# A change to a kernel

A Trainium2 kernel in raw Bass. Each change is traced through the code before it is run; then its result is given, and at the end why.

## The inputs

From the reference program:

~~~python
D_MODEL = 1024
BATCH = 1
SEQ = 1024
DEPTH = 1
HEAD_DIM = 64
ATTN_HEADS = 8
ATTN_W = ATTN_HEADS * HEAD_DIM
CONV_W = 256
MEM_HEADS = 4
MEM_W = MEM_HEADS * HEAD_DIM
MIX_W = ATTN_W + CONV_W + MEM_W
N_MEM = 256
DILATED_PATTERNS = ((128, 1), (512, 4), (2048, 16))
ROPE_THETA = 500000.0
ROT_DIM = HEAD_DIM // 4
CONV_K = 31
FFN_CONV_K = 3
D_FF = 2816
IN_COLS = 3 * ATTN_W + 2 * CONV_W + MEM_W
SPLITS = (ATTN_W, 2 * ATTN_W, 3 * ATTN_W, 3 * ATTN_W + 2 * CONV_W)
NORM_EPS = 1e-6
NEG_INF = -1e30
GRID_W = 64
CTX_LEN = 256
ROPE_THETA_2 = 10000.0
F32 = jnp.float32
A_HEADS = 4
A_QK = HEAD_DIM
A_V = 2 * HEAD_DIM
A_QBLOCK = 128
B_HEADS = 4
B_DK = HEAD_DIM // 2
B_DV = HEAD_DIM
B_GATE_RANK = 16
B_GATE_TAU = 16.0
B_CHUNK = 64
C_HEADS = 4
C_DH = HEAD_DIM
NA_ROWS = 8
NA_COLS = 16
A_WIDTH = A_HEADS * A_V
B_WIDTH = B_HEADS * B_DV
C_WIDTH = C_HEADS * C_DH
MIX_WIDTH = A_WIDTH + B_WIDTH + C_WIDTH
IN_WIDTH = sum(IN_SIZES)
N_GROUPS = 4
EXPERTS_PER_GROUP = 8
TOP_K = 2
def setup_inputs(seed=0):
    out = dict(first_inputs(seed))
    for name, value in second_inputs(seed + 1).items():
        if name != "x":
            out[name + "_2"] = value
    return out
def setup_inputs(seed=0):
    import zlib
    import numpy as np
    out = dict(_drawn_inputs(seed))
    spreads = {}
    factors = {'mix_norm_g': 5.757,
     'mem_norm_g': 8.0,
     'q_norm_g': 8.0,
     'k_norm_g': 8.0,
     'mq_norm_g': 8.0,
     'mk_norm_g': 8.0,
     'conv_dw_b': 4.134,
     'conv_ln_g': 5.199,
     'conv_ln_b': 6.263,
     'ffn_norm_g': 3.53,
     'ffn_dw_b': 3.458,
     'b_mod_2': 2.802,
     'norm1_g_2': 8.0,
     'norm2_g_2': 5.651,
     'diff_lambda_2': 4.728,
     'diff_sub_g_2': 43.133,
     'gla_w_decay_2': 3.892,
     'gla_b_decay_2': 8.0,
     'gla_norm_g_2': 8.0,
     'na_rel_bias_2': 64.0,
     'b_router_group_2': 8.0,
     'b_router_expert_2': 27.761,
     'final_g_2': 8.823}
    for name, (base, spread) in spreads.items():
        noise = np.random.default_rng([zlib.crc32(name.encode()), seed]).standard_normal(out[name].shape)
        drawn = base * np.exp(spread * noise) if base else spread * noise
        out[name] = jnp.asarray(drawn.astype(out[name].dtype))
    for name, factor in factors.items():
        out[name] = (out[name] * factor).astype(out[name].dtype)
    return out
~~~

## The kernel

This version passes the check below. Parts that the changes do not touch are left out, as marked.

~~~python
from contextlib import ExitStack
import numpy as np
import concourse.bass as bass
from concourse import mybir
F32 = mybir.dt.float32
I32 = mybir.dt.int32
U32 = mybir.dt.uint32
U8 = mybir.dt.uint8
ACT = mybir.ActivationFunctionType
ALU = mybir.AluOpType
AX = mybir.AxisListType
P = 128
T = 1024
# ... lines 14 to 16 left out
NCTX = 256
FF = 2816
KF = FF // P
BANK = 512
EPS = 1e-6
NEG = -1e30
SCALE = 64.0 ** -0.5
class Phase:
    def __init__(self, nc, tag):
        self.nc, self.tag, self.ctx, self.sems = nc, tag, ExitStack(), []
# ... lines 27 to 32 left out
    def sb(self, name, shape, dt=F32):
        return self.ctx.enter_context(self.nc.sbuf_tensor(f"{self.tag}_{name}", shape, dt))
    def ps(self, name, shape, dt=F32):
        return self.ctx.enter_context(self.nc.psum_tensor(f"{self.tag}_{name}", shape, dt))
    def sem(self, name):
        self.sems.append(self.nc.alloc_semaphore(f"{self.tag}_{name}"))
        return self.sems[-1]
class Steps:
    def __init__(self, eng, sem):
        self.eng, self.sem, self.n, self.i, self.k = eng, sem, 0, None, 0
# ... lines 43 to 47 left out
    def done(self, ins):
        ins.then_inc(self.sem, 1)
        if self.i is None:
            self.n += 1
            self.eng.wait_ge(self.sem, self.n)
        else:
            self.k += 1
            self.eng.wait_ge(self.sem, self.i * self.per + (self.n + self.k))
def chunks(n, size=BANK):
    return [(a, min(size, n - a)) for a in range(0, n, size)]
# ... lines 58 to 62 left out
    def __init__(self, nc, sb, tag, w_dram, K, count, first=0):
        self.dram, self.K, self.count, self.first = w_dram, K, count, first
        self.R = 4 if K <= KD else 2
# ... lines 66 to 70 left out
    def start(self, sp):
        for u in range(min(self.R, self.count)):
            self.load(sp, 0, u)
class Loads:
    def __init__(self, copies, weights=None):
        self.copies, self.weights = copies, weights
    def start(self, sp):
        if self.weights:
            self.weights.start(sp)
        for dst, src, sem in self.copies:
            sp.dma_start(dst, src).then_inc(sem, 16)
def head_norm(nc, tag, cst, x, gain, blk=64, eps_rows=None, gate=None, ahead=None):
    tiles = x.shape[1]
    per = P // blk
    window = cst[f"window{blk}"]
    at_ = (window.shape[1] - per) // 2
    with Phase(nc, tag) as ph:
        sq = ph.sb("sq", [P, 2, T])
        rows = ph.sb("rows", [P, tiles, TT, per])
# ... lines 90 to 98 left out
        with nc.Block() as block:
            if ahead:
                @block.sync
                def _(sp):
                    ahead.start(sp)
# ... lines 104 to 139 left out
            def _(dve):
# ... lines 141 to 149 left out
                def widen(i):
                    dve.wait_ge(rooted, i + 1)
                    V.reciprocal(flat(rows, i), flat(rows, i)).then_inc(inverted, 1)
# ... lines 153 to 155 left out
                    V.tensor_copy(wide[:, i % 2, :].rearrange("p (t h n) -> p t h n", t=TT, h=per), rows[:, i].unsqueeze(
                        3).broadcast_to([P, TT, per, blk])).then_inc(widened, 1)
# ... lines 158 to 169 left out
                    if i:
                        widen(i - 1)
                    if i >= 2:
                        finish(i - 2)
# ... lines 174 to 191 stand in the diff
        groups = [[(u, x) for u in range(2) for x in range(seen)]]
    else:
        groups = [[(u, x) for x in range(a, min(a + 4, seen))] for u in range(2) for a in range(0, seen, 4)]
    ng = len(groups)
    heads = 1 if diff is not None else 2
    with Phase(nc, tag) as ph:
        if scratch is None:
            prob = ph.sb("prob", [P, NP, 2, NS])
        else:
# ... lines 201 to 207 stand in the diff
        mixing = ph.sb("mixing", [P, I, 2])
        if packed:
            s_ps = ph.ps("s_ps", [P, 5, BANK])[:].rearrange("p a n -> p (a n)").rearrange("p (s u n) -> p s u n", s=1, u=2)
        else:
            s_ps = ph.ps("s_ps", [P, SB, 2, wide])
        x_ps = ph.ps("x_ps", [P, 3 if packed else 4, BANK])
# ... lines 214 to 260 stand in the diff
                            pe.wait_ge(half_done, i + 1)
                        mm = nc.tensor.matmul(s_ps[:, i % SB, u, o:o + w], q[r, m, t * P:(t + 1) * P],
                                              keys[s][0][r, m, a:a + w], start=True, stop=True)
                        if packed and u == 0 and o == T:
                            mm.then_inc(half_done, 1)
                    mm.then_inc(s_ready, 1)
                def turn(i):
                    for g, group in enumerate(groups):
                        j = i * ng + g
                        if g == 0 or (diff is None and group[0][0] != groups[g - 1][0][0]):
                            pe.wait_ge(d_ready, i + 1 if diff is not None else 2 * i + group[-1][0] + 1)
                        if j >= 2:
                            pe.wait_ge(t_free, j - 1)
# ... lines 274 to 276 left out
                        mm.then_inc(t_ready, 1)
                def values(j, part=0, of=1):
                    m = j // 2
                    if part == 0:
# ... lines 281 to 303 stand in the diff
                scores(1)
                for i in range(I):
                    if i + 2 < I:
                        scores(i + 2)
                    if PT == 2 and i >= 4:
                        values(i // 4 - 1, i % 4, 4)
                        turn(i)
                        continue
                    if i % 4 == 0 and i:
                        values(i // 4 - 1)
                    turn(i)
# ... lines 315 to 323 stand in the diff
                    nc.scalar.activation(p, p, ACT.Exp, bias=negm[:, i, u:u + 1], scale=-1.0,
                                         accum_out=den[:, i, u:u + 1]).then_inc(p_ready, 1)
                def keep(i, g):
                    t, j = i % tiles, i * ng + g
# ... lines 328 to 346 stand in the diff
                    for g in range(ng):
                        keep(i, g)
            @block.vector
            def _(dve):
                st = Steps(dve, step)
                V = nc.vector
                def top(i, u):
                    m, t = i // tiles, i % tiles
                    if u == 0:
                        dve.wait_ge(s_ready, i + 1)
                        if i >= NP:
# ... lines 358 to 368 stand in the diff
                    if diff is None:
                        for u in range(2):
                            dve.wait_ge(p_ready, 2 * i + u + 1)
                            st.done(V.reciprocal(mixing[:, i, u:u + 1], den[:, i, u:u + 1]))
                            V.tensor_scalar(prob[:, a, u, :], prob[:, a, u, :], mixing[:, i, u:u + 1], None,
                                            ALU.mult).then_inc(d_ready, 1)
                    else:
                        dve.wait_ge(p_ready, 2 * i + 2)
# ... lines 377 to 379 left out
                        V.scalar_tensor_tensor(out=prob[:, a, 0, :], in0=prob[:, a, 1, :], scalar=mixing[:, i, 1:2],
                                               in1=prob[:, a, 0, :], op0=ALU.mult, op1=ALU.add).then_inc(d_ready, 1)
                def result(j):
                    dve.wait_ge(o_ready, j + 1)
                    V.tensor_copy(out[:, j // 2, j % 2 * BANK:j % 2 * BANK + BANK], o_banks[j % PO]).then_inc(o_free, 1)
# ... lines 385 to 397 left out
def dilated_attention(nc, cst, pairs, q, k, v, vc, vc_in, bias, bias_in):
    out = q
    tiles = T // P
    I = pairs * tiles
    NP, PT = 3, 2
    parts = ([("class", c, x) for x in range(2) for c in range(4)] + [("near", t, t % tiles) for t in range(5)])
    with Phase(nc, "a1") as ph:
        prob = ph.sb("prob", [P, NP, 2, 4 * P])
        probT = ph.sb("probT", [P, PT, 2, 4, 4 * P])
        ends = ph.sb("ends", [P, pairs, P])
        negm, den, mixing = (ph.sb(s, [P, I, 2]) for s in ("negm", "den", "mixing"))
        s_ps = ph.ps("s_ps", [P, 2, 2, BANK])
        t_ps = ph.ps("t_ps", [P, 2, BANK])
        o_ps = ph.ps("o_ps", [P, 2, BANK])
        joined, s_ready, max_ready, p_ready, scaled = (ph.sem(s) for s in (
            "joined", "s_ready", "max_ready", "p_ready", "scaled"))
        t_ready, t_free, o_ready, o_free, step = (ph.sem(s) for s in ("t_ready", "t_free", "o_ready", "o_free", "step"))
# ... lines 415 to 419 left out
        with nc.Block() as block:
# ... lines 421 to 486 left out
                def exps(i, u):
                    act.wait_ge(max_ready, 2 * i + u + 1)
                    p = prob[:, i % NP, u, :]
                    nc.scalar.activation(p, p, ACT.Exp, bias=negm[:, i, u:u + 1], scale=-1.0,
                                         accum_out=den[:, i, u:u + 1]).then_inc(p_ready, 1)
                def keep(i, u):
                    if i % 4 == 0 and i // 4 >= PT and u == 0:
                        act.wait_ge(o_ready, i // 4 - PT + 1)
                    act.wait_ge(t_ready, 2 * i + u + 1)
                    nc.scalar.activation(probT[:, i // 4 % PT, u, i % 4, :], t_ps[:, u, :], ACT.Copy).then_inc(t_free, 1)
# ... lines 497 to 507 left out
            def _(dve):
# ... lines 509 to 523 left out
                def scale(i):
                    for u in range(2):
                        dve.wait_ge(p_ready, 2 * i + u + 1)
                        st.done(V.reciprocal(mixing[:, i, u:u + 1], den[:, i, u:u + 1]))
                        p = prob[:, i % NP, u, :]
                        V.tensor_scalar(p, p, mixing[:, i, u:u + 1], None, ALU.mult).then_inc(scaled, 1)
                def result(j):
                    m, half = j // 2, j % 2
                    dve.wait_ge(o_ready, j + 1)
# ... lines 533 to 540 left out
                    ins.then_inc(o_free, 1)
                dve.wait_ge(bias_in, 16)
# ... lines 543 to 545 left out
                for i in range(I):
                    scale(i)
                    if i + 2 < I:
                        top(i + 2, 0)
                        top(i + 2, 1)
# ... lines 551 to 579 stand in the diff
    tiles = [("p", c) for c in order] + [("km", 0), ("km", 1), ("vm", 0), ("vm", 1)] + [("v", t) for t in range(TT)]
    J = {name: j for j, name in enumerate(tiles)}
    wide_items = ["rstd", "mean", "q0", "mrstd", "var", "q1", "q2", "q3", "k0", "k1", "k2", "k3", "m0", "m1", "km"]
    S_no = {name: j for j, name in enumerate(wide_items)}
# ... lines 584 to 586 left out
    with Phase(nc, tag) as ph:
        R = 3
# ... lines 589 to 601 left out
        heads = ph.sb("heads", [40, 8, 64])
        cos, sin = ph.sb("cos", [P, T]), ph.sb("sin", [P, T])
        acc = ph.ps("acc", [P, 2, T])
        S = ph.ps("S", [P, T])
        M = ph.ps("M", [P, T])
        posi = proj[:, 10, :].bitcast(I32)
        ang, turns, red = proj[:, 11, :], proj[:, 12, :], proj[:, 13, :]
        window, most = cst["window64"], 18
# ... lines 610 to 617 left out
        x_squared, sum_added, scaled, tile_done, dve_kept, act_kept, S_ready, S_free, M_ready, M_free = (ph.sem(s) for s in (
            "x_squared", "sum_added", "scaled", "tile_done", "dve_kept", "act_kept", "S_ready", "S_free", "M_ready", "M_free"))
# ... lines 620 to 622 left out
        squared, summed, rooted, inverted, heads_ready, step = (ph.sem(s) for s in (
            "squared", "summed", "rooted", "inverted", "heads_ready", "step"))
# ... lines 625 to 919 left out
                def keep(j):
                    kind, c = tiles[j]
                    dve.wait_ge(tile_done, j + 1)
                    if kind == "p":
                        V.tensor_tensor(proj[:, c, :], acc[:, j % 2, :], rstd[:], ALU.mult).then_inc(dve_kept, 1)
                    else:
                        V.tensor_tensor(km[:, c, :], acc[:, j % 2, 0:NMEM], mrstd[:], ALU.mult).then_inc(dve_kept, 1)
# ... lines 927 to 1000 left out
                    ins = V.tensor_copy(heads[g:g + 8], cst["ident"][g:g + 8, g:g + 8].unsqueeze(2).broadcast_to([8, 8, 64]))
# ... lines 1002 to 1004 left out
                V.tensor_tensor(diag[:], cst["ident"].unsqueeze(1).broadcast_to([P, TT, P]),
                                tok[:].unsqueeze(2).broadcast_to([P, TT, P]), ALU.mult).then_inc(tok_ready, 1)
# ... lines 1007 to 1037 left out
                V.tensor_tensor(diag[:, 0:2, :], cst["ident"].unsqueeze(1).broadcast_to([P, 2, P]),
                                mtok[:].unsqueeze(2).broadcast_to([P, 2, P]), ALU.mult).then_inc(mtok_ready, 1)
# ... lines 1040 to 1085 left out
        low = V[:, KF * P:KF * P + 4 * T].rearrange("p (k t) -> p k t", k=4)
# ... lines 1087 to 1108 left out
        done, dve_kept, act_kept, scaled, squared, sum_added, tok_ready, tok_inverted, rstd_ready, step = (ph.sem(s) for s in (
            "done", "dve_kept", "act_kept", "scaled", "squared", "sum_added", "tok_ready", "tok_inverted", "rstd_ready", "step"))
# ... lines 1111 to 1118 left out
        def slot(x):
            return ring[:, pos[x] % 4, :]
# ... lines 1121 to 1264 left out
                V_.tensor_tensor(diag, cst["ident"].unsqueeze(1).broadcast_to([P, TT, P]),
                                 tok[:].unsqueeze(2).broadcast_to([P, TT, P]), ALU.mult).then_inc(tok_inverted, 1)
# ... lines 1267 to 1329 left out
    pairs = [(10, 11), (0, 1), (2, 3), (4, 5), (12, 13), (14, 15), (6, 16)]
    M = len(pairs)
    order = [8, 9] + [c for pair in pairs for c in pair] + [LOW]
    rows = [(0, t) for t in range(TR)] + [(1, t) for t in (TT, TT + 1)] + [(1, t) for t in range(TT)]
# ... lines 1334 to 1343 left out
    def place(c):
        return {8: 0, 9: 1, LOW: 0}[c] if c in (8, 9, LOW) else next(
            2 * ((m + 1) % 2) + pair.index(c) for m, pair in enumerate(pairs) if c in pair)
# ... lines 1347 to 1350 left out
        early = ph.sb("early", [P, 4, T])
# ... lines 1352 to 1364 left out
        spare = hidden[:, KF - 1, BANK:T]
# ... lines 1366 to 1374 left out
        d_ready = [down_ready, ph.sem("d_ready1")]
# ... lines 1376 to 1380 left out
        done, dve_kept, act_kept, c_done, multiplied, summed, squared, sum_added, step = (ph.sem(s) for s in (
            "done", "dve_kept", "act_kept", "c_done", "multiplied", "summed", "squared", "sum_added", "step"))
        prod_done, sum_kept, tsum_ready, wsum_ready = (ph.sem(s) for s in ("prod_done", "sum_kept", "tsum_ready", "wsum_ready"))
        tok_ready, tok_root, tok_inverted, spread, scaled, normed = (ph.sem(s) for s in (
            "tok_ready", "tok_root", "tok_inverted", "spread", "scaled", "normed"))
# ... lines 1386 to 1691 left out
                    V_.tensor_tensor(diag[:, 4 * x:4 * x + 4, :], cst["ident"].unsqueeze(1).broadcast_to([P, 4, P]),
                                     t.unsqueeze(2).broadcast_to([P, 4, P]), ALU.mult).then_inc(tok_inverted, 1)
# ... lines 1694 to 1760 left out
                    def of(j):
                        dve.wait_ge(prod_done, pos["s", m, j] + 1)
                        return bank(("s", m, j))
# ... lines 1764 to 1773 left out
                def turn(y):
                    c = turned[y]
                    dve.wait_ge(swapped[y % 2], 16 * 8 * (y // 2 + 1))
                    V_.tensor_tensor(pr[:, c, :], pr[:, c, :], cos, ALU.mult)
                    st.done(V_.tensor_tensor(partner[:, y % 2, :], partner[:, y % 2, :], sin, ALU.mult))
                    st.done(V_.tensor_tensor(pr[:, c, :], pr[:, c, :], partner[:, y % 2, :], ALU.add))
                    dve.sem_inc(swap_free, 1)
# ... lines 1781 to 1785 left out
                V_.tensor_tensor(cdiag, cst["ident"].unsqueeze(1).broadcast_to([P, 2, P]),
                                 ctok[:].unsqueeze(2).broadcast_to([P, 2, P]), ALU.mult).then_inc(tok_inverted, 1)
# ... lines 1788 to 1804 left out
        step, prod_ready, sum_ready, exp_ready, ready = (ph.sem(s) for s in (
            "step", "prod_ready", "sum_ready", "exp_ready", "ready"))
        with nc.Block() as block:
            @block.scalar
            def _(act):
                act.wait_ge(sum_ready, 1)
                nc.scalar.activation(lam[:], sum_ps[:], ACT.Exp).then_inc(exp_ready, 1)
            @block.tensor
            def _(pe):
                pe.wait_ge(prod_ready, 1)
                nc.tensor.matmul(sum_ps[:], cst["ones"], lam[:], start=True, stop=True).then_inc(sum_ready, 1)
# ... lines 1816 to 1821 left out
                nc.vector.tensor_scalar(sub_g, vecs["sub_g"], 0.8, None, ALU.mult)
# ... lines 1823 to 1830 left out
TT = T // P
# ... lines 1832 to 1839 left out
    C = T // P
    N = len(GLA_HALVES)
    chunk = "p (c t) -> p c t"
    q, k, kc = pr[:, 14, :], pr[:, 6, :], pc[:, 6, :]
    low, low_c = pr[:, 7, :], pc[:, 7, :]
# ... lines 1845 to 1849 left out
        pairs = [V[:, x * 2 * T:(x + 1) * 2 * T].rearrange("p (a t) -> p a t", a=2) for x in range(3)]
# ... lines 1851 to 1856 left out
        S = ph.sb("S", [P, 2, C, 4 * 64])
# ... lines 1858 to 1861 left out
        ps = ph.ps("ps", [P, 8, BANK])
# ... lines 1863 to 1869 left out
        place = (0, 1, 2, 3, 0, 2, 3, 0)
# ... lines 1871 to 1874 left out
        z_ready, read, log_ready, step, own = (ph.sem(s) for s in ("z_ready", "read", "log_ready", "step", "own"))
        scaled, args, powers, weighed, keys_ready, turned, kT_ready, decays, qe_ready = (ph.sem(s) for s in (
            "scaled", "args", "powers", "weighed", "keys_ready", "turned", "kT_ready", "decays", "qe_ready"))
# ... lines 1878 to 2375 left out
            def _(pool):
                pool.wait_ge(ids_kept, 1)
                for u in range(NR):
                    pool.wait_ge(row_stored[u], 16 * len(range(u, TT, NR)))
                pool.indirect_dma_start(xb[0:BR, 0, :], None, h2_dram,
                                        bass.IndirectOffsetOnAxis(ap=r["ids"][0:BR, 0:1], axis=0)).then_inc(x_ready[0], 16)
# ... lines 2382 to 2567 left out
                def turn(i, u):
                    pe.wait_ge(x_ready[u], i * 16 + 16)
                    pe.wait_ge(xT_ready, i * 2 + (u + 1))
                    for k in range(KD):
                        mm = nc.tensor.transpose(x_ps[:, k, 0:BR], xb[0:BR, u, k * P:(k + 1) * P], cst["ident"][0:BR, 0:BR])
                    mm.then_inc(turned, 1)
# ... lines 2574 to 2700 left out
def combine(nc, tag, cst, r, y_dram, h, out):
    NF, NX, NS = 3, 3, 4
    with Phase(nc, tag) as ph:
# ... lines 2704 to 2714 left out
        with nc.Block() as block:
            @block.gpsimd
            def _(pool):
                for t in range(TT):
                    if t >= NF:
                        pool.wait_ge(mixed, t - NF + 1)
                    for a in range(2):
                        pool.indirect_dma_start(f[:, t % NF, a, :], None, y_dram,
                                                bass.IndirectOffsetOnAxis(ap=r["slot"][:, a, t:t + 1], axis=0)
                                                ).then_inc(got[t % NF], 16)
# ... lines 2725 to 2775 left out
            def _(act):
                for t in range(TT):
                    act.wait_ge(mixed, t + 1)
                    nc.scalar.activation(sq[:], x[:, t % NX, :], ACT.Square, accum_out=ss[:, t:t + 1]).then_inc(squared, 1)
                    act.wait_ge(squared, t + 1)
                    nc.scalar.activation(rms[:, t:t + 1], ss[:, t:t + 1], ACT.Sqrt, bias=cst["eps"],
                                         scale=1.0 / D).then_inc(rooted, 1)
            @block.sync
            def _(sp):
                for t in range(TT):
                    sp.wait_ge(finished, t + 1)
                    sp.dma_start(out[t * P:(t + 1) * P, :], x[:, t % NX, :]).then_inc(stored[t % NX], 16)
                for u in range(NX):
                    sp.wait_ge(stored[u], 16 * len(range(u, TT, NX)))
def second_block(nc, din, cst, vecs, h, mod, neg_lam, sub_g, pr, pc, v2, vr, o2_first):
    with ExitStack() as ctx:
# ... lines 2792 to 2810 stand in the diff
            return outer.enter_context(nc.sbuf_tensor(name, shape, dt))
        h2_dram = nc.dram_tensor("h2_dram", (T, D), F32).ap()
        slot, gates = keep("slot", [P, 2, TT], I32), keep("gates", [P, 2, TT])
        blk, ids = keep("blk", [P, NB], I32), keep("ids", [P, NBI], I32)
        count, first_expert = keep("count", [P, 2], I32), keep("first_expert", [P, 1], I32)
        g4, top = keep("g4", [P, TT, 4]), keep("top", [P, TT])
# ... lines 2817 to 2820 left out
        u_ready = [nc.alloc_semaphore("u_ready0"), nc.alloc_semaphore("u_ready1")]
        x_ready = [nc.alloc_semaphore("x_ready0"), nc.alloc_semaphore("x_ready1")]
        with nc.sbuf_tensor("wb", [P, KD, 2 * P], F32) as wb:
# ... lines 2824 to 2831 left out
def constants():
# ... lines 2833 to 2843 left out
    near = logs((abs(near_keys - 64 - (4 * r + c)) <= 64).astype(int))
# ... lines 2845 to 2847 left out
    far_wrap = strided(4 * (near_keys - (240 + r) % 256))
    dilated = np.concatenate([near, far, near_wrap, far_wrap], axis=1)
    t = np.arange(T)
    inv2 = (np.float32(10000.0) ** (-np.arange(16, dtype=f) / np.float32(16))).astype(f)
# ... lines 2852 to 2867 stand in the diff
             "before": before, "freq": freq, "eps": np.full((P, 1), EPS, f), "one": np.ones((P, 1), f), "zero": np.zeros((P, 1), f),
             "heads32": np.kron(np.eye(4), np.ones((32, 1))).astype(f),
# ... lines 2870 to 2876 stand in the diff
        def sb(name, shape, dt=F32):
            return ctx.enter_context(nc.sbuf_tensor(name, shape, dt))
        width = sum(a.shape[1] for a in small.values())
# ... lines 2880 to 2890 left out
        y_dram = nc.dram_tensor("y_dram", (NB * BR, T), F32).ap()
        h_dram = nc.dram_tensor("h_dram", (P, KD, T), F32).ap()
        y_filled, x_back, h_back, down_ready = (nc.alloc_semaphore(x) for x in ("y_filled", "x_back", "h_back", "down_ready"))
# ... lines 2894 to 2896 left out
        with ExitStack() as stack:
            def inner(name, shape, dt=F32):
                return stack.enter_context(nc.sbuf_tensor(name, shape, dt))
# ... lines 2900 to 2907 left out
            with nc.sbuf_tensor("dil", [P, 1216], F32) as dil, nc.sbuf_tensor("vc", [P, 4, 2, BANK], F32) as vc, \
# ... lines 2909 to 2911 left out
                    def _(sp):
                        sp.dma_start(dil[:], din["dilated"]).then_inc(dil_in, 16)
                        for s in range(4):
                            for c in range(4):
                                sp.dma_start(vc[32 * s:32 * s + 32, c], v[c:P:4, s:TT:4, :]).then_inc(vc_in, 16)
                        sp.dma_start(y_dram.rearrange("(b p) n -> p b n", p=P),
                                     din["cos2"].unsqueeze(1).to_broadcast([P, NB * BR // P, T])).then_inc(y_filled, 16)
# ... lines 2919 to 2980 left out
def more(x, d, v, tables, col, wtiles, wrows):
# ... lines 2982 to 2994 left out
    for i in range(2):
        dec[16 * i:16 * i + 16, i] = x["gla_w_decay_2"][0, i]
    d["w_dec"] = np.concatenate([dec] * 4, axis=0)
# ... lines 2998 to 3008 stand in the diff
    lam[0:64] = x["diff_lambda_2"][0].T
    d["final_row"] = x["final_g_2"]
    d["c"] = np.concatenate([x["c_2"][0], x["c_ctx_2"]])
# ... lines 3012 to 3017 left out
def kernel(**inputs):
# ... lines 3019 to 3022 left out
    din = {k: nc.dram_tensor(f"in_{k}", a.shape, mybir.dt.from_np(a.dtype), kind="ExternalInput").ap()
# ... lines 3024 to 3029 left out
~~~

## The check

Each version is built for the chip and then run in the instruction-level simulator with its race detector on. The run must end, and the outputs must be finite and agree with the reference within bounds. A version can fail by a data race, a semaphore race, a deadlock, NaN or inf, wrong values, a read of memory that it has not written, or a refusal by the build. The simulator fills memory that was never written with NaN and refuses most reads of bytes that still belong to an earlier tile.

## Change 1, to the kernel above

~~~diff
--- before.py
+++ after.py
@@ -174,18 +174,17 @@
                 widen(tiles - 1)
                 for i in range(max(tiles - 2, 0), tiles):
                     finish(i)
-def attention(nc, tag, cst, pairs, q, keys, v, KT, bias=None, diff=None, window=None, scratch=None, ahead=None, scale_q=False):
+def attention(nc, tag, cst, pairs, q, keys, v, KT, diff=None, scratch=None, ahead=None):
     out = q
     tiles = T // P
     I = pairs * tiles
     nk = sum(n for _, n in keys)
-    seen = KT if window is None else len(window[0])
+    seen = KT
     NS = seen * P
     wide = -(-NS // BANK) * BANK
     SB = 2 if wide == BANK else 1
     NP = 3
     packed = diff is not None
-    slots = seen if window is None else seen + 1
     if diff is not None:
         groups = [[(0, x) for x in range(a, min(a + 4, seen))] for a in range(0, seen, 4)]
     elif seen <= 2:
@@ -201,7 +200,7 @@
             spare = scratch[:].rearrange("p a b -> p (a b)")
             prob = spare[:, 0:NP * 2 * NS].rearrange("p (a u n) -> p a u n", a=NP, u=2)
         PT = 2 if diff is not None else 1
-        probT = ph.sb("probT", [P, PT, heads, slots, BANK])
+        probT = ph.sb("probT", [P, PT, heads, seen, BANK])
         probT = [probT[:, b] for b in range(PT)]
         negm = ph.sb("negm", [P, I, 2])
         den = diff[1] if diff is not None else ph.sb("den", [P, I, 2])
@@ -214,47 +213,25 @@
         t_banks = [x_ps[:, 0, :], x_ps[:, 1, :]]
         o_banks = [x_ps[:, 2, :]] if packed else [x_ps[:, 2, :], x_ps[:, 3, :]]
         PO = len(o_banks)
-        scaled_q, s_ready, max_ready, p_ready, d_ready = (ph.sem(s) for s in (
-            "scaled_q", "s_ready", "max_ready", "p_ready", "d_ready"))
+        s_ready, max_ready, p_ready, d_ready = (ph.sem(s) for s in ("s_ready", "max_ready", "p_ready", "d_ready"))
         t_ready, t_free, o_ready, o_free, step = (ph.sem(s) for s in ("t_ready", "t_free", "o_ready", "o_free", "step"))
-        bias_ready = ph.sem("bias_ready") if window is not None else None
         half_done = ph.sem("half_done") if packed else None
-        def first_tile(j):
-            return min(window[t][0] for t in range(j % 2 * 4, j % 2 * 4 + 4))
-        def slot(t, x):
-            if window is None:
-                return x
-            return window[t][x] - first_tile(t // 4) if x < seen - 2 else x + 1
         with nc.Block() as block:
             if ahead:
                 @block.sync
                 def _(sp):
                     ahead.start(sp)
-            if window is not None:
-                @block.gpsimd
-                def _(pool):
-                    bias[0](pool, bias_ready, max_ready)
             @block.tensor
             def _(pe):
                 def scores(i):
                     m, t = i // tiles, i % tiles
-                    if t == 0 and scale_q:
-                        pe.wait_ge(scaled_q, m + 1)
                     if i >= SB:
                         pe.wait_ge(max_ready, 2 * (i - SB + 1))
                     if packed:
                         runs = [(0, 1, T, 0, NCTX), (1, 0, 256, 256, BANK), (0, 0, 0, 0, BANK), (1, 0, 768, 768, 256),
                                 (0, 0, BANK, BANK, BANK), (1, 1, T, 0, NCTX), (1, 0, 0, 0, 256)]
                     else:
-                        if window is None:
-                            parts = [(0, a, a, w) for a, w in chunks(keys[0][1])]
-                        else:
-                            k0, nw = window[t][0] * P, (seen - 2) * P
-                            parts = [(0, a, k0 + a, w) for a, w in chunks(nw)]
-                        if len(keys) > 1:
-                            at_ = NS - keys[1][1]
-                            parts += [(1, at_, 0, min(keys[1][1], BANK - at_ % BANK))]
-                        runs = [(u, s, o, a, w) for s, o, a, w in parts for u in range(2)]
+                        runs = [(u, 0, a, a, w) for a, w in chunks(keys[0][1]) for u in range(2)]
                     for u, s, o, a, w in runs:
                         r = slice(64 * u, 64 * u + 64)
                         if packed and u and o == 0:
@@ -281,23 +258,14 @@
                         pe.wait_ge(t_free, (4 * j + 4) * ng)
                         if j >= PO:
                             pe.wait_ge(o_free, j - PO + 1)
-                    if window is None:
-                        parts = [(x, x, 0, BANK) for x in range(seen)]
-                    else:
-                        own = range(j % 2 * 4, j % 2 * 4 + 4)
-                        parts = [(seen - 1, KT - 2, 0, BANK), (seen, KT - 1, 0, BANK)]
-                        for kt in range(first_tile(j), first_tile(j) + 6):
-                            mine = [t for t in own if window[t][0] <= kt <= window[t][seen - 3]]
-                            parts.append((kt - first_tile(j), kt, (mine[0] - own[0]) * P, len(mine) * P))
                     o = o_banks[j % PO]
-                    for y, (x, kt, a, w) in enumerate(parts):
-                        if not part * len(parts) <= y * of < (part + 1) * len(parts):
+                    for x in range(seen):
+                        if not part * seen <= x * of < (part + 1) * seen:
                             continue
                         for u in range(heads):
                             M = P // heads
-                            mm = nc.tensor.matmul(o[M * u:M * u + M, a:a + w], v[:, kt, m * P + M * u:m * P + M * u + M],
-                                                  probT[j % PT][:, u, x, a:a + w], start=(y == 0),
-                                                  stop=(y == len(parts) - 1))
+                            mm = nc.tensor.matmul(o[M * u:M * u + M, :], v[:, x, m * P + M * u:m * P + M * u + M],
+                                                  probT[j % PT][:, u, x, :], start=(x == 0), stop=(x == seen - 1))
                     if part == of - 1:
                         mm.then_inc(o_ready, 1)
                 scores(0)
@@ -315,9 +283,6 @@
                 values(I // 4 - 1)
             @block.scalar
             def _(act):
-                def prepare(m):
-                    if scale_q:
-                        nc.scalar.activation(q[:, m, :], q[:, m, :], ACT.Copy, scale=-SCALE).then_inc(scaled_q, 1)
                 def exps(i, u):
                     act.wait_ge(max_ready, 2 * i + u + 1)
                     p = prob[:, i % NP, u, :]
@@ -328,19 +293,16 @@
                     if i % 4 == 0 and i // 4 >= PT and g == 0:
                         act.wait_ge(o_ready, i // 4 - PT + 1)
                     act.wait_ge(t_ready, j + 1)
-                    to = [(u, slot(t, x)) for u, x in groups[g]]
+                    to = groups[g]
                     cuts = [y for y in range(len(to) + 1) if y in (0, len(to)) or to[y][1] != to[y - 1][1] + 1]
                     for a, b in zip(cuts, cuts[1:]):
                         ins = nc.scalar.activation(
                             probT[i // 4 % PT][:, to[a][0], to[a][1]:to[a][1] + b - a, t % 4 * P:(t % 4 + 1) * P],
                             t_banks[j % 2][:, a * P:b * P].rearrange("p (x n) -> p x n", n=P), ACT.Copy)
                     ins.then_inc(t_free, 1)
-                prepare(0)
                 for u in range(2):
                     exps(0, u)
                 for i in range(I):
-                    if i % tiles == 3 and i // tiles + 1 < pairs:
-                        prepare(i // tiles + 1)
                     if i + 1 < I:
                         exps(i + 1, 0)
                         exps(i + 1, 1)
@@ -358,11 +320,7 @@
                             dve.wait_ge(t_ready, (i - NP + 1) * ng)
                     s = s_ps[:, i % SB, u, 0:NS]
                     p, low = prob[:, i % NP, u, :], negm[:, i, u:u + 1]
-                    if bias is not None:
-                        b = bias[1](dve, bias_ready, m, u, t)
-                        ins = V.tensor_tensor_reduce(p, s, b, 1.0, 3.0e38, ALU.add, ALU.min, low)
-                    else:
-                        ins = V.tensor_scalar(p, s, 1.0 if diff is None else -SCALE, 3.0e38, ALU.mult, ALU.min, accum_out=low)
+                    ins = V.tensor_scalar(p, s, 1.0 if diff is None else -SCALE, 3.0e38, ALU.mult, ALU.min, accum_out=low)
                     ins.then_inc(max_ready, 1)
                 def mix(i):
                     a = i % NP
@@ -551,29 +509,178 @@
                     if i % 4 == 3 and i >= 4:
                         result(i // 4 - 1)
                 result(I // 4 - 1)
-def near_biases(near, tab, made, near_in):
-    classes = [(0, 8, 0), (1, 6, 0), (2, 4, 1), (6, 2, 2), (7, 0, 2)]
-    first = [c[0] for c in classes]
-    def of(t):
-        return max(x for x in range(5) if first[x] <= t)
-    def combine(pool, bias_ready, max_ready):
-        nc = pool.bass
-        pool.wait_ge(near_in, 32)
-        nc.gpsimd.memset(made[:, :, :, 640:896], 0.0)
-        for m in range(2):
-            for c, (t, d0, mask) in enumerate(classes):
-                n = m * 5 + c
-                if n >= 2:
-                    until = (n - 2) // 5 * 8 + (first + [8])[(n - 2) % 5 + 1]
-                    pool.wait_ge(max_ready, 2 * until)
+def near_attention(nc, din, cst, q, k, kx, v, vn, bias, bias_in, vn_in, scratch, ahead):
+    out = q
+    pairs, tiles = 2, T // P
+    I = pairs * tiles
+    NP, PT, NK = 3, 2, 5 * P
+    first_key = (0, 8, 24, 32)
+    parts = [("ctx", 3, 0)] + [("near", c, x) for c in range(4) for x in range(3)] + [("ctx", 4, 1)]
+    with Phase(nc, "an") as ph:
+        prob = scratch[:, 0:NP * 2 * NK].rearrange("p (a u n) -> p a u n", a=NP, u=2)
+        qn = scratch[:, NP * 2 * NK:NP * 2 * NK + pairs * T].rearrange("p (m r c n) -> p m r c n", m=pairs, r=2, c=4)
+        probT = ph.sb("probT", [P, PT, 2, 4, NK])
+        negm, den, mixing = (ph.sb(x, [P, I, 2]) for x in ("negm", "den", "mixing"))
+        s_ps = ph.ps("s_ps", [P, 5 * BANK])[:].rearrange("p (u b n) -> p u b n", u=2, b=2)
+        t_ps = ph.ps("t_ps", [P, 2, BANK])
+        o_ps = ph.ps("o_ps", [P, BANK])
+        cleared, placed_q, s_ready, max_ready, negated, p_ready, scaled = (ph.sem(x) for x in (
+            "cleared", "placed_q", "s_ready", "max_ready", "negated", "p_ready", "scaled"))
+        t_ready, t_free, o_ready, o_free, step = (ph.sem(x) for x in ("t_ready", "t_free", "o_ready", "o_free", "step"))
+        groups = [[(0, x) for x in range(4)], [(1, x) for x in range(4)], [(0, 4), (1, 4)]]
+        with nc.Block() as block:
+            @block.sync
+            def _(sp):
+                ahead.start(sp)
+                for i in range(3, I):
+                    sp.wait_ge(max_ready, 2 * (i - 2))
+                    sp.dma_start(bias[:, i % 3, :, 0:3 * P], din["near"][i].rearrange("p (u n) -> p u n", u=2)).then_inc(
+                        bias_in[i % 3], 16)
+            @block.gpsimd
+            def _(pool):
+                for b in range(3):
+                    nc.gpsimd.memset(bias[:, b, :, 3 * P:5 * P], 0.0).then_inc(cleared, 1)
+            @block.tensor
+            def _(pe):
+                def scores(i):
+                    m, t = i // tiles, i % tiles
+                    R, C = t // 4, t % 4
+                    if C == 0:
+                        pe.wait_ge(placed_q, i // 4 + 1)
+                    if i >= 2:
+                        pe.wait_ge(max_ready, 2 * (i - 1))
+                    def runs(u):
+                        base = NK * (2 * u + i % 2)
+                        cuts = [0] + [x for x in range(P, NK, P) if x == 3 * P or (base + x) % BANK == 0] + [NK]
+                        return list(zip(cuts, cuts[1:]))
+                    both = [(u, a, b) for u in range(2) for a, b in runs(u)]
+                    both.sort(key=lambda x: (x[1], x[0]))
+                    for u, a, b in both:
+                        r = slice(64 * u, 64 * u + 64)
+                        if i and (NK * (2 * u + i % 2) + a) // BANK == 2:
+                            pe.wait_ge(s_ready, 2 * i)
+                        if a < 3 * P:
+                            keys = k[r, m, :].rearrange("p (r c) -> p r c", c=64)[
+                                :, 4 * R + a // 32:4 * R + b // 32, first_key[C]:first_key[C] + 32]
+                        else:
+                            keys = kx[r, m, a - 3 * P:b - 3 * P]
+                        mm = nc.tensor.matmul(s_ps[:, u, i % 2, a:b], qn[r, m, R, C, :], keys, start=True, stop=True)
+                        if a == max(x[1] for x in both if x[0] == u):
+                            mm.then_inc(s_ready, 1)
+                def turn(i):
+                    for g, group in enumerate(groups):
+                        j = 3 * i + g
+                        if g < 2:
+                            pe.wait_ge(scaled, 2 * i + g + 1)
+                        if j >= 2:
+                            pe.wait_ge(t_free, j - 1)
+                        for y, (u, x) in enumerate(group):
+                            mm = nc.tensor.transpose(t_ps[:, j % 2, y * P:(y + 1) * P], prob[:, i % NP, u, x * P:(x + 1) * P],
+                                                     cst["ident"])
+                        mm.then_inc(t_ready, 1)
+                def values(j, part=0, of=1):
+                    m, R = j // 2, j % 2
+                    if part == 0:
+                        pe.wait_ge(t_free, 12 * j + 12)
+                        if j == 0:
+                            pe.wait_ge(vn_in, 16 * 16)
+                        if j >= 1:
+                            pe.wait_ge(o_free, j)
+                    for y, (kind, a, b) in enumerate(parts):
+                        if not part * len(parts) <= y * of < (part + 1) * len(parts):
+                            continue
+                        for u in range(2):
+                            o, f = o_ps[64 * u:64 * u + 64, :], slice(m * P + 64 * u, m * P + 64 * u + 64)
+                            if kind == "ctx":
+                                lhsT, rhs = v[:, TT + b, f], probT[:, j % PT, u, :, a * P:(a + 1) * P]
+                            else:
+                                lhsT = vn[:, 4 * (a // 2) + R + b, 256 * (a % 2) + f.start:256 * (a % 2) + f.stop]
+                                rhs = probT[:, j % PT, u, a, b * P:(b + 1) * P]
+                                o = o[:, a * P:(a + 1) * P]
+                            mm = nc.tensor.matmul(o, lhsT, rhs, start=(y == 0), stop=(y == len(parts) - 1))
+                    if part == of - 1:
+                        mm.then_inc(o_ready, 1)
+                scores(0)
+                scores(1)
+                for i in range(I):
+                    if i + 2 < I:
+                        scores(i + 2)
+                    if i >= 4:
+                        values(i // 4 - 1, i % 4, 4)
+                    turn(i)
+                values(I // 4 - 1)
+            @block.scalar
+            def _(act):
+                def place(m, R):
+                    nc.scalar.activation(qn[:, m, R].rearrange("p c (a b) -> p c a b", b=16),
+                                         q[:, m, R * BANK:(R + 1) * BANK].rearrange("p (a c b) -> p c a b", c=4, b=16),
+                                         ACT.Copy, scale=SCALE).then_inc(placed_q, 1)
+                def exps(i, u):
+                    act.wait_ge(negated, i + 1)
+                    p = prob[:, i % NP, u, :]
+                    nc.scalar.activation(p, p, ACT.Exp, bias=negm[:, i, u:u + 1],
+                                         accum_out=den[:, i, u:u + 1]).then_inc(p_ready, 1)
+                def keep(i, g):
+                    if i % 4 == 0 and i // 4 >= PT and g == 0:
+                        act.wait_ge(o_ready, i // 4 - PT + 1)
+                    act.wait_ge(t_ready, 3 * i + g + 1)
+                    b = i // 4 % PT
+                    if g < 2:
+                        ins = nc.scalar.activation(probT[:, b, g, i % 4, 0:4 * P], t_ps[:, (3 * i + g) % 2, :], ACT.Copy)
+                    else:
+                        ins = nc.scalar.activation(probT[:, b, :, i % 4, 4 * P:5 * P],
+                                                   t_ps[:, (3 * i + g) % 2, 0:2 * P].rearrange("p (u n) -> p u n", u=2), ACT.Copy)
+                    ins.then_inc(t_free, 1)
+                for m in range(pairs):
+                    for R in range(2):
+                        place(m, R)
                 for u in range(2):
-                    nc.gpsimd.tensor_tensor(made[:, n % 2, u, 0:640], near[:, mask, :],
-                                            tab[:, m * 2 + u, d0 * 64:d0 * 64 + 640], ALU.subtract).then_inc(bias_ready, 1)
-    def use(dve, bias_ready, m, u, t):
-        n = m * 5 + of(t)
-        dve.wait_ge(bias_ready, 2 * n + u + 1)
-        return made[:, n % 2, u, :]
-    return combine, use
+                    exps(0, u)
+                for i in range(I):
+                    if i + 1 < I:
+                        exps(i + 1, 0)
+                        exps(i + 1, 1)
+                    for g in range(3):
+                        keep(i, g)
+            @block.vector
+            def _(dve):
+                st = Steps(dve, step)
+                V = nc.vector
+                def top(i, u):
+                    if u == 0:
+                        dve.wait_ge(bias_in[i % 3], 16 * (i // 3 + 1))
+                        dve.wait_ge(s_ready, 2 * i + 2)
+                        if i < 3:
+                            dve.wait_ge(cleared, i + 1)
+                        if i >= NP:
+                            dve.wait_ge(t_ready, 3 * (i - NP + 1))
+                    V.tensor_tensor_reduce(prob[:, i % NP, u, :], s_ps[:, u, i % 2, :], bias[:, i % 3, u, :], 1.0, -3.0e38,
+                                           ALU.add, ALU.max, negm[:, i, u:u + 1]).then_inc(max_ready, 1)
+                    if u == 1:
+                        dve.wait_ge(max_ready, 2 * i + 2)
+                        V.tensor_scalar(negm[:, i, :], negm[:, i, :], -1.0, None, ALU.mult).then_inc(negated, 1)
+                def scale(i):
+                    for u in range(2):
+                        dve.wait_ge(p_ready, 2 * i + u + 1)
+                        st.done(V.reciprocal(mixing[:, i, u:u + 1], den[:, i, u:u + 1]))
+                        p = prob[:, i % NP, u, :]
+                        V.tensor_scalar(p, p, mixing[:, i, u:u + 1], None, ALU.mult).then_inc(scaled, 1)
+                def result(j):
+                    m, R = j // 2, j % 2
+                    dve.wait_ge(o_ready, j + 1)
+                    V.tensor_copy(out[:, m, R * BANK:(R + 1) * BANK].rearrange("p (a c b) -> p c a b", c=4, b=16),
+                                  o_ps[:].rearrange("p (c a b) -> p c a b", c=4, b=16)).then_inc(o_free, 1)
+                for i in range(2):
+                    for u in range(2):
+                        top(i, u)
+                for i in range(I):
+                    scale(i)
+                    if i + 2 < I:
+                        top(i + 2, 0)
+                        top(i + 2, 1)
+                    if i % 4 == 3 and i >= 4:
+                        result(i // 4 - 1)
+                result(I // 4 - 1)
 def front(nc, din, cst, pack, vec, vecs, n, proj, conv, km, v, vm, spare):
     tag = "f1"
     order = [0, 2, 1, 3] + list(range(4, 14))
@@ -2792,19 +2899,21 @@
             def sb(name, shape, dt=F32):
                 return ctx.enter_context(nc.sbuf_tensor(name, shape, dt))
             diff_den = sb("diff_den", [P, 4 * TT, 2])
-            with nc.semaphore("near_in") as near_in:
-                attention(nc, "ad", cst, 4, pr[:, 8:12, :], [(pr[:, 0:4, :], T), (pc[:, 0:4, :], NCTX)], v2[:, :, 0:512],
-                          TT + 2, diff=(neg_lam[:], diff_den), scratch=h)
-                tab = sb("tab", [P, 4, 18 * 64])
-                spare = h[:].rearrange("p a b -> p (a b)")
-                near = spare[:, 3 * 2 * 896:3 * 2 * 896 + 3 * 640].rearrange("p (a n) -> p a n", a=3)
-                made = pr[:, 0:4, :].rearrange("p a b -> p (a b)")[:, 0:4 * 896].rearrange("p (a u n) -> p a u n", a=2, u=2)
-                tables = Loads([(near, din["near"], near_in), (tab[:], din["rpb"], near_in)])
-                head_norm(nc, "hs", cst, pr[:, 8:12, :], sub_g, blk=P, eps_rows=diff_den[:, :, 0], ahead=tables)
-                window = [[min(max(2 * t - 4, 0), 6) // 2 + x for x in range(5)] + [TT, TT + 1] for t in range(TT)]
-                attention(nc, "an", cst, 2, pr[:, 12:14, :], [(pr[:, 4:6, :], T), (pc[:, 4:6, :], NCTX)],
-                          v2[:, :, 512:768], TT + 2, bias=near_biases(near, tab, made, near_in), window=window, scratch=h,
-                          scale_q=True, ahead=o2_first)
+            attention(nc, "ad", cst, 4, pr[:, 8:12, :], [(pr[:, 0:4, :], T), (pc[:, 0:4, :], NCTX)], v2[:, :, 0:512],
+                      TT + 2, diff=(neg_lam[:], diff_den), scratch=h)
+            bias_in = [ctx.enter_context(nc.semaphore(f"near_in{b}")) for b in range(3)]
+            vn_in = ctx.enter_context(nc.semaphore("vn_in"))
+            bias = pr[:, 0:4, :].rearrange("p a b -> p (a b)")[:, 0:3 * 10 * P].rearrange("p (a u n) -> p a u n", a=3, u=2)
+            vn = v2[:, 0:TT, 0:512]
+            early = [(bias[:, i, :, 0:3 * P], din["near"][i].rearrange("p (u n) -> p u n", u=2), bias_in[i]) for i in range(3)]
+            for c, col in enumerate((0, 8, 24, 32)):
+                for s in range(4):
+                    a = 64 * (s % 2) + col
+                    early.append((vn[32 * s:32 * s + 32, c // 2 * 4:c // 2 * 4 + 4, c % 2 * 256:c % 2 * 256 + 256],
+                                  v2[a:a + 32, s // 2:TT:2, 512:768], vn_in))
+            head_norm(nc, "hs", cst, pr[:, 8:12, :], sub_g, blk=P, eps_rows=diff_den[:, :, 0], ahead=Loads(early))
+            near_attention(nc, din, cst, pr[:, 12:14, :], pr[:, 4:6, :], pc[:, 4:6, :], v2[:, :, 512:768], vn, bias, bias_in, vn_in,
+                           h[:].rearrange("p a b -> p (a b)"), o2_first)
 def experts_block(nc, din, cst, vecs, h, h_dram, mod, a2, big, pc, vr, V, w_o2, dec_in, y_dram, y_filled, out, stack):
     with ExitStack() as outer:
         def keep(name, shape, dt=F32):
@@ -2852,16 +2961,6 @@
     ang_r, ang_c = (t // 64).astype(f)[:, None] * inv2, (t % 64).astype(f)[:, None] * inv2
     cos2 = np.tile(np.concatenate([np.cos(ang_r)] * 2 + [np.cos(ang_c)] * 2, axis=1).T, (2, 1)).astype(f)
     sin2 = np.tile(np.concatenate([-np.sin(ang_r), np.sin(ang_r), -np.sin(ang_c), np.sin(ang_c)], axis=1).T, (2, 1)).astype(f)
-    p = np.arange(P)
-    near = np.zeros((P, 8, 10, 64), f)
-    for q in range(8):
-        r, base = 2 * q + p // 64, min(max(2 * q - 4, 0), 6)
-        r0 = np.clip(r - 4, 0, 8)
-        c0 = np.clip(p % 64 - 8, 0, 48)
-        kr, kc = base + np.arange(10), np.arange(64)
-        rows = (kr[None] >= r0[:, None]) & (kr[None] < r0[:, None] + 8)
-        colm = (kc[None] >= c0[:, None]) & (kc[None] < c0[:, None] + 16)
-        near[:, q] = np.where(rows[:, :, None] & colm[:, None, :], 0, -NEG)
     window64, window128 = np.zeros((P, 38), f), np.zeros((P, 7), f)
     window64[0:64, 18] = window64[64:, 19] = window128[:, 3] = 1
     small = {"ones": np.ones((P, P), f), "ident": ident, "window64": window64, "window128": window128,
@@ -2870,7 +2969,7 @@
              "index": np.tile(np.arange(E_, dtype=f) - 1024, (P, 1)),
              "block": np.tile(np.arange(NB, dtype=f), (P, 1)), "lane": np.tile(np.arange(P, dtype=f), (P, 1)),
              "token": (np.arange(P)[:, None] + P * np.arange(TT)[None, :]).astype(f)}
-    return small, {"dilated": dilated, "cos2": cos2, "sin2": sin2, "near": near.reshape(P, 8 * 640)}
+    return small, {"dilated": dilated, "cos2": cos2, "sin2": sin2}
 def program(nc, din, out, upto=99):
     small, tables = constants()
     with ExitStack() as ctx:
@@ -2998,11 +3097,18 @@
     i, j = np.arange(P)[:, None], np.arange(P)[None, :]
     d["gla_masks"] = np.stack([((i // (2 * m_) == j // (2 * m_)) & (i // m_ != j // m_)).astype(np.uint8) for m_ in GLA_HALVES],
                               axis=1)
-    d["cos2"], d["sin2"], d["near"] = tables["cos2"], tables["sin2"], tables["near"].reshape(P, TT, 640)[:, [0, 2, 6]]
-    p = np.arange(P)
-    dr = np.clip(np.arange(18)[None, :] - p[:, None] // 64 - 1, 0, 14)
-    dc = np.clip(np.arange(64)[None, :] - p[:, None] % 64 + 15, 0, 30)
-    d["rpb"] = x["na_rel_bias_2"][0][:, dr[:, :, None], dc[:, None, :]].transpose(1, 0, 2, 3).reshape(P, 4, 18 * 64)
+    d["cos2"], d["sin2"] = tables["cos2"], tables["sin2"]
+    p, y = np.arange(P)[:, None], np.arange(3 * P)[None, :]
+    near = np.full((4, TT, P, 3 * P), NEG, w.dtype)
+    for t in range(TT):
+        row, c = 8 * (t // 4) + p // 16, 16 * (t % 4) + p % 16
+        key_row, key_col = 4 * (t // 4) + y // 32, (0, 8, 24, 32)[t % 4] + y % 32
+        row0, col0 = np.clip(row - 4, 0, 8), np.clip(c - 8, 0, 48)
+        seen = (key_row >= row0) & (key_row < row0 + 8) & (key_col >= col0) & (key_col < col0 + 16)
+        dr, dc = np.where(seen, key_row - row + 7, 0), np.where(seen, key_col - c + 15, 0)
+        for i in range(4):
+            near[i, t][seen] = x["na_rel_bias_2"][0, i][dr, dc][seen]
+    d["near"] = near.reshape(2, 2, TT, P, 3 * P).transpose(0, 2, 3, 1, 4).reshape(2 * TT, P, 6 * P)
     d["w_route"] = wrows(np.concatenate([x["w_router_group_2"][0], x["w_router_expert_2"][0]], axis=1))
     d["w_eup"], d["w_edown"] = x["w_expert_up_2"][0], x["w_expert_down_2"][0]
     lam = np.zeros((P, 4), w.dtype)
~~~

### Trace

1. Hunks in order.
- `attention` loses `bias`, `window`, `scale_q`, `slots`; `probT` becomes `[P, PT, heads, seen, BANK]`.
- `scaled_q`, `bias_ready`, `slot`, the gpsimd block and `prepare` go; `scores`, `values`, `keep` and `top` keep their window-free branch.
- `near_biases` gives way to `near_attention`: `prob` and `qn` in `h`, `probT`, PSUM `s_ps` (5 banks), `t_ps` (2), `o_ps` (1), twelve semaphores.
- `second_block`: `bias` over `pr[:, 0:4]`, `vn` over `v2[:, 0:8, 0:512]`, `bias_in[0..2]`, `vn_in`, 19 early DMAs.
- `constants` drops `near`; `more` builds `d["near"]` as (16, 128, 768).

2. Do the waits removed from `attention` leave a gap? `scaled_q` was waited on only under `scale_q`, and `bias_ready` existed only with `window`. With `window is None` the old code had `slots == seen`, `slot(t, x) == x` and `parts = (x, x, 0, BANK)`, which the new lines reproduce. Other callers of `attention` stand in left-out lines.

3. Space. PSUM takes 5 + 2 + 1 = 8 banks, the full count. Of the 8192 elements of `h`, `prob` takes 3·2·640 = 3840 and `qn` 2048. `bias` takes 3840 of 4096. `probT` is 40960 bytes against the old 32768 plus 18432 for `tab`, so SBUF use shrinks.

4. Layout of `s_ps`: `base = 640 * (2u + i % 2)`, 512 elements a bank.
- i even, u=0: 0–640, runs [0,384], [384,512], [512,640], banks 0, 0, 1.
- i odd, u=0: 640–1280, runs [0,384], [384,640], banks 1, 2.
- i even, u=1: 1280–1920, runs [0,256], [256,384], [384,640], banks 2, 3, 3.
- i odd, u=1: 1920–2560, runs [0,128], [128,384], [384,640], banks 3, 4, 4.

No matmul crosses a bank. `start=True` clears bits and leaves data, and nothing accumulates here. The even and odd buffers share banks 1, 2 and 3.

5. TensorE against TensorE. u=0 and u=1 are different row tiles, and they meet only in bank 2. From i=1 on, `pe.wait_ge(s_ready, 2 * i)` stands before each bank-2 run. For i=1 the order is (u0,0), (u1,0), (u1,128), then the wait for 2 before (u0,384), with no increment of trip 1 issued yet. For i=2 only (u0,0) precedes the wait for 4. That wait separates the two row tiles.

6. TensorE against VectorE. `top(0, 0)` waits for `bias_in[0] >= 16`, `s_ready >= 2` and `cleared >= 1`, then reads `s_ps[:, 0, 0, :]`, elements 0–640, banks 0 and 1, on all 128 partitions. `scores(1)` follows `scores(0)` directly. `if i >= 2` skips the `max_ready` wait. `placed_q` is waited on only at C == 0, and the first run has (640 + 0)//512 = 1, so the bank-2 wait is skipped too. Its first matmul writes 640–1024 in bank 1, on 128 partitions. Does anything order that write with the read by `top(0, 0)`? The read is ordered only after the increments of `scores(0)`, and the write waits for nothing from VectorE. `top(0, 1)` likewise reads banks 2 and 3 while `scores(1)` writes 1024–1280 and 1920–2048.

Middle trip: `scores(6)` waits for `max_ready >= 10`, which means `top(4)` is done. It writes banks 0 to 3, and `top(5)`, gated by `s_ready >= 12` (`scores(5)`), reads banks 1 to 4. Last trip: `scores(15)` waits for 28 (`top(13)`) and is unordered with `top(14)`.

The Trainium skill, "PSUM — Partial Sum Buffer", states that two engines on one bank and quadrant collide even at disjoint columns, and that guarding must go by bank, not by address. The `max_ready` wait guards by address only. This is an unordered bank conflict, present on every trip from i=1.

7. `bias`. The early DMAs write columns 0:384 of slots 0–2 and the memsets write 384:640, under `cleared >= i + 1`. `pr[:, 0:4]` held the keys of "ad", whose block precedes; the phase-exit lines are left out. The reload for i=3 waits for `max_ready >= 2`, so `top(0)` has finished with slot 0, and `top(3, 0)` waits for `bias_in[0] >= 32`. For i=15 the reload waits for 26 (`top(12)`) and the reader for 96, the sixth load of slot 0. Each semaphore has one DMA in flight. The gpsimd memsets touch SBUF only.

8. `vn`. Key row 4q + s lies in tile 2q + s//2 at partition 64·(s % 2) + col, matching `v2[a:a + 32, s // 2:TT:2, 512:768]`. Source columns 512:768 and destination columns 0:512 are disjoint. `values` reads index `4 * (a // 2) + R + b`, at most 7, for key rows 4(R + b) + s, the same rows as `4 * R + a // 32` in `scores`. Sixteen DMAs give 256, the value in `pe.wait_ge(vn_in, 16 * 16)`.

9. Values. For R=0 the queries see rows 0–10 within keys 0–11; for R=1 rows 4–15 within 4–15. Columns: C=1 needs 8–38 of 8–39, C=2 needs 24–54 of 24–55, C=3 needs 40–63 of 32–63. `dr = key_row - row + 7` agrees with the old table at t=0, d0=8. The sign is now +SCALE, a maximum, a negation and Exp at default scale. Masked entries of −1e30 stay finite and give 0. `place` and `result` use the same `p c a b` permutation, and the host's `row, c` follow it. No numeric fault appears.

10. `o_ps`. At y=0 each u writes all 512 columns of its own two quadrants with `start=True`, and later parts add. `values(1)` at i=8 waits for `o_free >= 1`, raised by `result(0)` after `o_ready >= 1`, so writer and reader of that bank alternate.

11. `t_ps`, `prob`, `probT`, `negm`. `turn` step j waits for `t_free >= j - 1`, the copy out of the same bank at j − 2. `top(3, 0)` waits for `t_ready >= 3` before reusing `prob` slot 0. `keep(8, 0)` waits for `o_ready >= 1` before overwriting `probT` slot 0. The negation waits for `max_ready >= 2i + 2` and `exps` for `negated >= i + 1`. Each reuse has its wait.

12. Cycles? At i=4 `values(0)` needs `t_free >= 12`: `keep(3)` follows `exps(4)`, which needs `top(4)`, which needs `scores(4)` and `turn(1)`, both issued earlier. `result(0)` follows `top(9)`, which needs `scores(9)` (issued at i=7) and `t_ready >= 21` (`turn(6)`). The closing `values(3)` needs `o_free >= 3` from `result(2)` at i=15, whose `o_ready` came before `turn(15)`. All waits can be met.

13. Weighing. The printed lines show no operand that the hardware rules forbid, no cycle and no indexing fault. The fault found is step 6: the 640-wide score buffers share banks 1, 2 and 3, and no semaphore orders the matmuls of `scores(i + 1)` with the reads of `top(i)`. The missing order holds on every schedule, first at `scores(1)` against `top(0, 0)` in bank 1. The remaining doubt is whether the detector reports disjoint columns of one bank. The forecast is a data race in the form of a PSUM bank conflict.

Verdict before the run: it fails with a data race (chance of passing: 17 in 100).

### Result

The version failed with a data race.

~~~text
PsumBankConflict: PSUM bank conflict (core 0): DVE READ(an_s_ps) and the earlier PE WRITE(an_s_ps) both use PSUM bank 1, partitions 0-31, and nothing orders them: the earlier instruction is PE instruction #3792 and engine DVE is only synchronized with PE instructions through #3791.
Prior Instruction I-9847 :  PE Matmult out=[dt.float32@an_s_ps_set+640:[[2560, 128], [1, 384]]] in=[dt.float32@big_set+4104:[[22528, 64], [64, 12], [1, 32]], dt.float32@h_set+3968:[[8192, 64], [1, 128]]] start_tensor_calc=True stop_tensor_calc=True tile_size=(64, 128) tile_position=(0, 0) 
Current Instruction I-10492 : DVE TENSOR_TENSOR_REDUCE_ADD_MAX wait:S[an_cleared]>=1 out=[dt.float32@h_set:[[8192, 128], [1, 640]], dt.float32@an_negm_set:[[32, 128], [1, 1]]] in=[dt.float32@an_s_ps_set:[[2560, 128], [1, 640]], dt.float32@big_set:[[22528, 128], [1, 640]], -300000000000000000000000000000000000000, 1] isa_opcode=174 verify=True op_name=TENSOR_TENSOR_REDUCE_ADD_MAX rd1_en=True subdim=0 shape=CustomDveShape.TTSS imm2=0.0 row=2 perf_max=0 stateful=False 
~~~

## Trying a fix

Step 6 found this fault. The matmul to `an_s_ps_set+640`, 384 columns in bank 1, is `scores(1)`; the DVE read of 640 columns is `top(0, 0)`, synchronized only through PE instruction #3791. A repair can make each `scores(i)` wait for `top(i - 1)`, because with `t_ps` and `o_ps` as they are the eight full banks leave no room for separate buffers.

~~~diff
--- before.py
+++ after.py
@@ -548,6 +548,6 @@
                     if C == 0:
                         pe.wait_ge(placed_q, i // 4 + 1)
-                    if i >= 2:
-                        pe.wait_ge(max_ready, 2 * (i - 1))
+                    if i:
+                        pe.wait_ge(max_ready, 2 * i)
                     def runs(u):
                         base = NK * (2 * u + i % 2)
~~~

`max_ready >= 2 * i` puts both reads of `top(i - 1)` before the first matmul of `scores(i)`, and `s_ready >= 2 * i + 2` puts `top(i)` after all of that trip, so banks 1, 2 and 3 alternate. No cycle arises: `top(i + 1)` needs only `turn(i - 2)` and `scale(i - 1)`, whose inputs TensorE issued before `scores(i + 2)`. A second fault, likely in what left-out lines load beside `vn` or `bias`, remains the main risk. Chance of passing: 83 in 100.

The patched version passed the check.

The run confirms that the added order clears the conflict; the patched version was not run on a chip. It cures the fault, a little more broadly than needed.

- The wait stands before the first run of `scores(i)`, which on even trips, whose first run is in bank 0, is earlier than needed: runs in bank 0 (even trips) or 4 (odd trips) need only the older wait for `top(i - 2)`, while the runs in banks 1, 2 and 3 need `top(i - 1)`.
- "needs only" is false: `top(i + 1)` also needs `scores(i + 1)` and its bias load.

Score writes no longer overlap the previous trip's reads; the bank-2 wait is now redundant.

## Why change 1 failed

The rule comes from the message and agrees with the Trainium skill, "PSUM — Partial Sum Buffer": two engines on one bank and quadrant must be kept apart even at disjoint columns.

The earlier `attention` code with `wide > BANK` was protected by `SB = 1` and the wait for `max_ready >= 2 * (i - SB + 1)`.

On a chip, an overlap in time raises the collision error and corrupts the reads.

The trace in hindsight. Step 6 decided it, and it rested on the bank table of step 4. The doubt in step 13 is settled: the detector reports disjoint columns of one bank. The conflicts in banks 2 and 3 and on later trips go unnamed in the message; they are the same missing order, and the wait in the patched version supplies it for them too. The trace named no second fault, and the run showed none. Steps 2 and 7 rested on left-out lines: the other callers of `attention` and the phase exit. Step 1 is wrong that `scores` keeps its window-free branch: the diff also removes `if len(keys) > 1:`, which did not depend on `window`, and step 2 did not weigh it. It matters only to a caller that is not packed and passes two key arrays; no such caller is printed, and the patched version passed.

To carry over. Compute the banks and quadrants that each PSUM buffer covers, above all when its width or its start is not a multiple of 512 fp32. Then check that semaphores order any two accesses by different engines to one bank and quadrant, reads included, even when they belong to different buffers.
